# Attention stage: unsplit fp32 probabilities for one key group of the longer query tiles, with the matching buffer and semaphore changes

A Trainium2 kernel in raw Bass, reviewed for correctness before it was run.

## The reference

~~~python
import jax, jax.numpy as jnp
from jax import lax
import numpy as np
D_MODEL = 1024
BATCH = 1
SEQ = 2048
DEPTH = 1
N_META = 16
CONV_WIDTH = 512
CONV_K = 31
N_HEADS = 8
HEAD_DIM = 64
ATTN_WIDTH = N_HEADS * HEAD_DIM
Q_BLOCK = 128
N_GROUPS = 8
EXPERTS_PER_GROUP = 8
N_EXPERTS = N_GROUPS * EXPERTS_PER_GROUP
TOP_K = 2
D_EXPERT = 256
ROW_BLOCK = 256
RMS_EPS = 1e-6
LN_EPS = 1e-5
IN_SPLITS = (2 * CONV_WIDTH, ATTN_WIDTH, ATTN_WIDTH, ATTN_WIDTH, N_HEADS, D_MODEL, D_MODEL)
IN_COLS = sum(IN_SPLITS)
kernel_name = "hybrid_conformer_fox_hmoe_block"
def rmsnorm(x, g):
    xf = x.astype(jnp.float32)
    y = xf * lax.rsqrt(jnp.mean(xf * xf, axis=-1, keepdims=True) + RMS_EPS)
    return (y * g.astype(jnp.float32)).astype(x.dtype)
def layernorm(x, g, b):
    xf = x.astype(jnp.float32)
    mu = jnp.mean(xf, axis=-1, keepdims=True)
    var = jnp.mean(jnp.square(xf - mu), axis=-1, keepdims=True)
    y = (xf - mu) * lax.rsqrt(var + LN_EPS)
    return (y * g.astype(jnp.float32) + b.astype(jnp.float32)).astype(x.dtype)
def conformer_conv(u, dw_w, dw_b, ln_g, ln_b, w_pw, b_pw):
    a = u[..., :CONV_WIDTH] * jax.nn.sigmoid(u[..., CONV_WIDTH:])
    a = lax.conv_general_dilated(a, dw_w[:, None, :], window_strides=(1,),
                                 padding=[(CONV_K - 1, 0)],
                                 dimension_numbers=('NWC', 'WIO', 'NWC'),
                                 feature_group_count=CONV_WIDTH) + dw_b
    a = jax.nn.silu(layernorm(a, ln_g, ln_b))
    return a @ w_pw + b_pw
def forgetting_attention(q, k, v, logf):
    L = q.shape[1]
    c = jnp.cumsum(logf, axis=1).transpose(0, 2, 1)
    scale = HEAD_DIM ** -0.5
    def block(q0, q1):
        t = jnp.arange(q0, q1)
        s = jnp.arange(q1)
        logits = jnp.einsum('bqhd,bkhd->bhqk', q[:, q0:q1], k[:, :q1]).astype(jnp.float32) * scale
        logits = logits + c[:, :, q0:q1, None] - c[:, :, None, :q1]
        logits = jnp.where(s[None, :] <= t[:, None], logits, -jnp.inf)
        p = jax.nn.softmax(logits, axis=-1)
        return jnp.einsum('bhqk,bkhd->bqhd', p.astype(v.dtype), v[:, :q1])
    n_blocks = (L - N_META) // Q_BLOCK
    bounds = [(0, N_META)] + [(N_META + i * Q_BLOCK, N_META + (i + 1) * Q_BLOCK) for i in range(n_blocks)]
    return jnp.concatenate([block(q0, q1) for (q0, q1) in bounds], axis=1)
def hierarchical_moe(xt, w_group, b_group, w_router, b_router, w_gate, w_up, w_down):
    N = xt.shape[0]
    g_logits = (xt @ w_group).astype(jnp.float32) + b_group.astype(jnp.float32)
    g_prob = jax.nn.softmax(g_logits, axis=-1)
    g_idx = jnp.argmax(g_logits, axis=-1).astype(jnp.int32)
    g_w = jnp.take_along_axis(g_prob, g_idx[:, None], axis=1)
    e_logits = ((xt @ w_router).astype(jnp.float32) + b_router.astype(jnp.float32)).reshape(N, N_GROUPS, EXPERTS_PER_GROUP)
    e_logits = jnp.take_along_axis(e_logits, g_idx[:, None, None], axis=1)[:, 0]
    top_l, top_i = lax.top_k(e_logits, TOP_K)
    w = jax.nn.softmax(top_l, axis=-1) * g_w
    A = N * TOP_K
    e_id = (g_idx[:, None] * EXPERTS_PER_GROUP + top_i.astype(jnp.int32)).reshape(A)
    tok = jnp.repeat(jnp.arange(N, dtype=jnp.int32), TOP_K)
    wa = w.reshape(A)
    order = jnp.argsort(e_id)
    se, stok, sw = e_id[order], tok[order], wa[order]
    counts = jnp.zeros((N_EXPERTS,), jnp.int32).at[e_id].add(1)
    start = jnp.cumsum(counts) - counts
    padded = (counts + ROW_BLOCK - 1) // ROW_BLOCK * ROW_BLOCK
    pend = jnp.cumsum(padded)
    pstart = pend - padded
    dest = pstart[se] + jnp.arange(A, dtype=jnp.int32) - start[se]
    n_blocks = -(-A // ROW_BLOCK) + N_EXPERTS
    P = n_blocks * ROW_BLOCK
    buf_tok = jnp.full((P,), N, jnp.int32).at[dest].set(stok)
    buf_w = jnp.zeros((P,), jnp.float32).at[dest].set(sw)
    blk_e = jnp.minimum(jnp.searchsorted(pend, jnp.arange(n_blocks, dtype=jnp.int32) * ROW_BLOCK, side='right'),
                        N_EXPERTS - 1).astype(jnp.int32)
    x_pad = jnp.concatenate([xt, jnp.zeros((1, xt.shape[1]), xt.dtype)], axis=0)
    xin = x_pad[buf_tok].reshape(n_blocks, ROW_BLOCK, xt.shape[1])
    def expert_block(args):
        xb, e = args
        hb = jax.nn.silu(xb @ w_gate[e]) * (xb @ w_up[e])
        return hb @ w_down[e]
    yb = lax.map(expert_block, (xin, blk_e)).reshape(P, xt.shape[1])
    y = yb.astype(jnp.float32) * buf_w[:, None]
    out = jax.ops.segment_sum(y, buf_tok, num_segments=N + 1)[:N]
    return out.astype(xt.dtype)
def setup_inputs(seed: int = 0) -> dict:
    key = jax.random.key(seed)
    ks = jax.random.split(key, 24)
    f32 = jnp.float32
    nrm = lambda k, shape, scale: jax.random.normal(k, shape, f32) * scale
    return {
        "x": nrm(ks[0], (BATCH, SEQ, D_MODEL), 1.0),
        "meta": nrm(ks[1], (N_META, D_MODEL), 1.0),
        "norm1_g": 1.0 + nrm(ks[2], (DEPTH, D_MODEL), 0.02),
        "w_in": nrm(ks[3], (DEPTH, D_MODEL, IN_COLS), D_MODEL ** -0.5),
        "b_in": nrm(ks[4], (DEPTH, IN_COLS), 0.02),
        "dw_w": nrm(ks[5], (DEPTH, CONV_K, CONV_WIDTH), CONV_K ** -0.5),
        "dw_b": nrm(ks[6], (DEPTH, CONV_WIDTH), 0.02),
        "conv_ln_g": 1.0 + nrm(ks[7], (DEPTH, CONV_WIDTH), 0.02),
        "conv_ln_b": nrm(ks[8], (DEPTH, CONV_WIDTH), 0.02),
        "w_conv_out": nrm(ks[9], (DEPTH, CONV_WIDTH, D_MODEL), CONV_WIDTH ** -0.5),
        "b_conv_out": nrm(ks[10], (DEPTH, D_MODEL), 0.02),
        "q_norm_g": 1.0 + nrm(ks[11], (DEPTH, HEAD_DIM), 0.02),
        "k_norm_g": 1.0 + nrm(ks[12], (DEPTH, HEAD_DIM), 0.02),
        "b_forget": jax.random.uniform(ks[13], (DEPTH, N_HEADS), f32, 1.0, 3.0),
        "w_attn_out": nrm(ks[14], (DEPTH, ATTN_WIDTH, D_MODEL), ATTN_WIDTH ** -0.5),
        "w_out": nrm(ks[15], (DEPTH, D_MODEL, D_MODEL), D_MODEL ** -0.5),
        "norm2_g": 1.0 + nrm(ks[16], (DEPTH, D_MODEL), 0.02),
        "w_group": nrm(ks[17], (DEPTH, D_MODEL, N_GROUPS), D_MODEL ** -0.5),
        "b_group": nrm(ks[18], (DEPTH, N_GROUPS), 0.01),
        "w_router": nrm(ks[19], (DEPTH, D_MODEL, N_EXPERTS), D_MODEL ** -0.5),
        "b_router": nrm(ks[20], (DEPTH, N_EXPERTS), 0.01),
        "w_gate": nrm(ks[21], (DEPTH, N_EXPERTS, D_MODEL, D_EXPERT), D_MODEL ** -0.5),
        "w_up": nrm(ks[22], (DEPTH, N_EXPERTS, D_MODEL, D_EXPERT), D_MODEL ** -0.5),
        "w_down": nrm(ks[23], (DEPTH, N_EXPERTS, D_EXPERT, D_MODEL), D_EXPERT ** -0.5),
    }
def reference(x, meta, norm1_g, w_in, b_in, dw_w, dw_b, conv_ln_g, conv_ln_b, w_conv_out, b_conv_out,
              q_norm_g, k_norm_g, b_forget, w_attn_out, w_out, norm2_g, w_group, b_group, w_router,
              b_router, w_gate, w_up, w_down):
    B = x.shape[0]
    h = jnp.concatenate([jnp.broadcast_to(meta[None].astype(x.dtype), (B, N_META, D_MODEL)), x], axis=1)
    L = h.shape[1]
    split_pts = list(np.cumsum(IN_SPLITS)[:-1])
    for l in range(DEPTH):
        xn = rmsnorm(h, norm1_g[l])
        proj = xn @ w_in[l] + b_in[l]
        u_conv, q, k, v, f_logit, gate_c, gate_a = jnp.split(proj, split_pts, axis=-1)
        y_conv = conformer_conv(u_conv, dw_w[l], dw_b[l], conv_ln_g[l], conv_ln_b[l],
                                w_conv_out[l], b_conv_out[l])
        q = rmsnorm(q.reshape(B, L, N_HEADS, HEAD_DIM), q_norm_g[l])
        k = rmsnorm(k.reshape(B, L, N_HEADS, HEAD_DIM), k_norm_g[l])
        v = v.reshape(B, L, N_HEADS, HEAD_DIM)
        logf = jax.nn.log_sigmoid(f_logit.astype(jnp.float32) + b_forget[l].astype(jnp.float32))
        o = forgetting_attention(q, k, v, logf).reshape(B, L, ATTN_WIDTH)
        y_attn = o @ w_attn_out[l]
        merged = jax.nn.sigmoid(gate_c) * y_conv + jax.nn.sigmoid(gate_a) * y_attn
        h = h + merged @ w_out[l]
        hn = rmsnorm(h, norm2_g[l]).reshape(B * L, D_MODEL)
        y_moe = hierarchical_moe(hn, w_group[l], b_group[l], w_router[l], b_router[l],
                                 w_gate[l], w_up[l], w_down[l])
        h = h + y_moe.reshape(B, L, D_MODEL)
    return h[:, N_META:]
_drawn_inputs = setup_inputs
def setup_inputs(seed=0):
    import zlib
    import numpy as np
    out = dict(_drawn_inputs(seed))
    spreads = {}
    factors = {'norm1_g': 3.673,
     'b_in': 2.807,
     'conv_ln_g': 3.786,
     'conv_ln_b': 4.315,
     'b_conv_out': 3.013,
     'q_norm_g': 6.257,
     'k_norm_g': 5.761,
     'norm2_g': 2.751,
     'b_group': 4.077,
     'b_router': 6.298}
    for name, (base, spread) in spreads.items():
        noise = np.random.default_rng([zlib.crc32(name.encode()), seed]).standard_normal(out[name].shape)
        drawn = base * np.exp(spread * noise) if base else spread * noise
        out[name] = __import__('jax').numpy.asarray(drawn.astype(out[name].dtype))
    for name, factor in factors.items():
        out[name] = (out[name] * factor).astype(out[name].dtype)
    return out
~~~

## The kernel before

This version passed the check below.

Parts that the change does not touch are left out, as marked.

~~~python
from contextlib import ExitStack
import concourse.bass as bass
import concourse.mybir as mybir
from concourse.alu_op_type import AluOpType as ALU
F32 = mybir.dt.float32
F32R = mybir.dt.float32r
BF16 = mybir.dt.bfloat16
I32 = mybir.dt.int32
U32 = mybir.dt.uint32
ACT = mybir.ActivationFunctionType
AX = mybir.AxisListType
P = 128
D = 1024
DC = D // P
SEQ = 2048
META = 16
L = META + SEQ
NT = SEQ // P
CW = 512
CT = CW // P
TAPS = 31
HEADS = 8
HD = 64
PAIRS = HEADS // 2
GROUPS = 8
PER_GROUP = 8
EXPERTS = GROUPS * PER_GROUP
DE = 256
RMS_EPS = 1e-6
LN_EPS = 1e-5
PAD = P - META
KT = NT + 1
KCOLS = KT * P
COL_Q = 2 * CW
COL_K = COL_Q + HEADS * HD
COL_V = COL_K + HEADS * HD
COL_F = COL_V + HEADS * HD
COL_G = COL_F + HEADS
CHUNKS = [(0, 412), (412, 412), (824, 412), (1236, 414), (1650, 414)]
XCHUNKS = [(META + 512 * i, 512) for i in range(SEQ // 512)]
TAP_SLOTS = 32
def register_waits(sem):
    passed = {}
    def wait(eng, semaphore, value):
        eng.wait_ge(semaphore, value)
        if not isinstance(value, int):
# ... lines 47 to 49 left out
            eng.sem_inc(passed[key], 1)
    return wait
def raw(ap):
    return ap.bitcast(F32)
def pair_matmuls(pe, out, lhs, rhs, first, last):
# ... lines 55 to 57 left out
def stage_project(nc, x, meta, norm1_g, w_in, b_in, dw_w, dw_b, q_norm_g, k_norm_g, b_forget,
                  conv_d, gate_d, qk_d, v_d, decay_d):
    with ExitStack() as ctx:
        def sb(name, shape, dt=F32):
            return ctx.enter_context(nc.sbuf_tensor("project_" + name, shape, dt))
        def sem(name):
            return nc.alloc_semaphore("project_" + name)
# ... lines 65 to 85 left out
        bank = ctx.enter_context(nc.psum_tensor("project_bank", [P, 8, 512], F32))
# ... lines 87 to 128 left out
        LATER_FIRST = [CHUNKS[i] for i in (1, 2, 3, 0, 4)]
        FRONT_CHUNKS = [LATER_FIRST, LATER_FIRST, XCHUNKS, XCHUNKS, XCHUNKS, XCHUNKS]
        N_FRONT, N_QK, N_V = 6 * CT, 2 * PAIRS, PAIRS
        FRONT_COUNT = [sum(len(c) - 1 for c in FRONT_CHUNKS[:j]) for j in range(7)]
        QK_COUNT = CT * FRONT_COUNT[6]
        V_COUNT = QK_COUNT + 4 * N_QK
        F_COUNT = V_COUNT + 4 * N_V
        XN = [0, 1]
        XIN = [3, 4]
# ... lines 138 to 205 left out
        def _(pool):
# ... lines 207 to 238 left out
            def split_w(n, b, loads, width=P):
# ... lines 240 to 243 left out
                nc.gpsimd.tensor_tensor(w_lo[:, b, :, 0:width], w_raw[:, b, :, 0:width],
                                        raw(w_hi[:, b, :, 0:width]), ALU.subtract).then_inc(w_split, 1)
            with pool.Fori(0, CT) as ct:
                for j in range(6):
# ... lines 248 to 256 left out
        def _(pe):
# ... lines 258 to 261 left out
            def turn_tokens(t, b, rows):
                pe.wait_ge(xn_ready, t + 3)
                pe.wait_ge(xn_lo_ready, t + 1)
                for c in range(DC):
                    m = nc.tensor.transpose(bank[:, 4 + 2 * b + c // 4, (c % 4) * P:(c % 4) * P + rows],
                                            work[0:rows, XN[b], c * P:(c + 1) * P], ident[0:rows, 0:rows])
                m.then_inc(xn_turned, 1)
            def project_rows(b, chunks, i, rows, width=P):
                at, size = chunks[i]
                for c in rows:
                    m = pair_matmuls(nc.tensor, bank[0:width, i, 0:size],
                                     (w_hi[:, b, c, 0:width], w_lo[:, b, c, 0:width]),
                                     (xnT_hi[:, c, at:at + size], xnT_lo[:, c, at:at + size]),
                                     c == 0, c == DC - 1)
                if c == DC - 1:
                    m.then_inc(chunk_done if i < len(chunks) - 1 else tile_done, 1)
            def project(n, b, chunks, uses, width=P, between=None):
                pe.wait_ge(w_split, n + 3)
# ... lines 280 to 287 left out
            BESIDE = {8: (0, range(0, 3)), 9: (0, range(3, 6)), 10: (0, range(6, 8)),
# ... lines 289 to 310 left out
            def pair_tile(it, b):
                def head_sum(g):
                    i, r = g % 5, g % 2
                    size = CHUNKS[i][1]
                    pe.wait_ge(bank_read[i], it * 2 + ((N_FRONT if i < 4 else 2 * CT) + g // 5 + 2))
                    pe.wait_ge(root2_ready, it * 10 + (g + 1))
                    nc.tensor.matmul(bank[:, 5 + r, 0:size], head_ones[:, :], sq[:, r, 0:size],
                                     start=True, stop=True).then_inc(sum_ready, 1)
                first = isinstance(it, int) and it == 0 and b == 0
                project(it * 2 + (N_FRONT + b), b, CHUNKS, (it * 2 + (N_FRONT + b), it * 2 + (2 * CT + b)),
                        between=lambda i: None if first and i == 0 else head_sum(5 * b + i - 1))
                if isinstance(it, int) and it * 2 + b == N_QK - 1:
                    head_sum(9)
            over_pair_tiles(pe, pair_tile)
            with pe.Fori(0, N_V // 2) as it:
                for b in range(2):
                    project(it * 2 + (N_FRONT + N_QK + b), b, CHUNKS,
                            (it * 2 + (N_FRONT + N_QK + b), it * 2 + (2 * CT + N_QK + b)))
                    for i in range(5):
                        pe.wait_ge(bank_read[i], it * 2 + ((N_FRONT if i < 4 else 2 * CT) + N_QK + b + 2))
                    for g in range(5):
                        r = (5 * b + g) % 2
                        pe.wait_ge(v_lo_ready, it * 10 + (5 * b + g + 1))
                        for t in range(4 * g, min(4 * g + 4, KT)):
                            m = nc.tensor.transpose(bank[:, 5 + r, (t % 4) * P:(t % 4 + 1) * P],
                                                    work[:, 0, t * P:(t + 1) * P], ident[:, :])
                        m.then_inc(v_turned, 1)
# ... lines 338 to 340 left out
        def _(act):
# ... lines 342 to 350 left out
            def tokens_hi(t, b, rows):
                wait(act, xn_turned, t + 1)
                col = t * P + META if rows == P else 0
                nc.scalar.activation(xnT_hi[:, :, bass.ds(col, rows)],
                                     bank[:, 4 + 2 * b:6 + 2 * b, :].rearrange("p b (c t) -> p (b c) t", t=P)[:, :, 0:rows],
# ... lines 356 to 388 left out
            def pair_tile(it, b):
# ... lines 390 to 395 left out
                def high_of(g):
                    at, size = CHUNKS[g % 5]
                    wait(act, qn_ready, it * 10 + (g + 1))
                    nc.scalar.activation(work[:, 1 + 2 * (g // 5 % 2), at:at + size].bitcast(F32R),
                                         work[:, 0, at:at + size], ACT.Copy).then_inc(q_hi_ready, 1)
                first = isinstance(it, int) and it * 2 + b == 0
                last = isinstance(it, int) and it * 2 + b == N_QK - 1
                wait(act, qk_stored[b], it * 32 + 16)
                for i, (at, size) in enumerate(CHUNKS):
# ... lines 405 to 457 left out
        def _(dve):
# ... lines 459 to 480 left out
            def tokens_lo(t, b, rows):
                dve.wait_ge(xn_hi_ready, t + 1)
                dst = bass.ds(t * P + META if rows == P else 0, rows)
                nc.vector.tensor_tensor(xnT_lo[:, :, dst],
                                        bank[:, 4 + 2 * b:6 + 2 * b, :].rearrange("p b (c t) -> p (b c) t", t=P)[:, :, 0:rows],
                                        raw(xnT_hi[:, :, dst]), ALU.subtract).then_inc(xn_lo_ready, 1)
            scale_tokens(0, 0, P)
            with dve.Fori(0, NT // 2 - 1) as it:
# ... lines 489 to 499 left out
            for t in range(8):
                nc.vector.tensor_scalar(gain[:, t:t + 1], gain_raw[:, t // 4:t // 4 + 1],
                                        HD ** -0.5 if t < 4 else 1.0, None, ALU.mult).then_inc(setup_step, 1)
            dve.wait_ge(setup_step, 8)
            nc.vector.tensor_tensor(gain_bias[:, :], gain[:, :], bias[:, 8:16], ALU.mult).then_inc(setup_step, 1)
# ... lines 505 to 511 left out
            with dve.Fori(0, CT) as ct:
# ... lines 513 to 518 left out
                for i in range(5):
                    dve.wait_ge(bank_read[i], (ct * 6 if i < 4 else ct * 2) + 3)
                base = ct * (TAP_SLOTS + 1)
                dve.wait_ge(conv_stored, ct * 16 + 16)
# ... lines 523 to 538 left out
            def pair_tile(it, b):
# ... lines 540 to 547 left out
                for i, (at, size) in enumerate(CHUNKS):
# ... lines 549 to 553 left out
                    nc.vector.tensor_tensor(work[:, 0, at:at + size], work[:, 0, at:at + size],
                                            inv_root[:, r, 0:size], ALU.mult).then_inc(qn_ready, 1)
                    if i >= 1 or not (isinstance(it, int) and it * 2 + b == 0):
                        low_of(g - 1)
                if isinstance(it, int) and it * 2 + b == N_QK - 1:
                    low_of(9)
            over_pair_tiles(dve, pair_tile)
# ... lines 561 to 596 left out
def stage_attend(nc, qk_d, v_d, decay_d, o_d, inv_d):
    with ExitStack() as ctx:
        def sb(name, shape, dt=F32):
            return ctx.enter_context(nc.sbuf_tensor("attend_" + name, shape, dt))
        def sem(name):
            return ctx.enter_context(nc.semaphore("attend_" + name))
        wait = register_waits(sem)
        ORDER = [i for j in range(NT // 2) for i in (NT - 1 - j, j)]
        UNITS = 2 * NT
        TILE = [ORDER[u % NT] for u in range(UNITS)]
        N_GROUP = [-(-(i + 2) // 4) for i in TILE]
        FIRST = [sum(N_GROUP[:u]) for u in range(UNITS + 1)]
        PAIR_GROUPS = FIRST[-1]
        AHEAD = 3
        LAG = 2
        BUF = 4
        GROUP = [(u, g) for u in range(UNITS) for g in range(N_GROUP[u])]
        keys = sb("keys", [P, 2, L], F32R)
        q_hi = sb("q_hi", [P, 2, SEQ], F32R)
        q_lo = sb("q_lo", [P, 2, SEQ], F32R)
        values = sb("values", [P, 2, KT, P], F32R)
        decay = sb("decay", [P, 2, L])
        scores = sb("scores", [P, BUF // 2, KCOLS])
        probs = sb("probs", [P, BUF, KCOLS])
        low = sb("low", [P, 4, 5])
        row_sum = sb("row_sum", [P, PAIRS * UNITS])
        inv_sum = sb("inv_sum", [P, PAIRS * UNITS])
        inv_rows = sb("inv_rows", [P, P])
        pT = sb("pT", [P, 3, 4, 2, P], F32R)
        o_raw = sb("o_raw", [P, 2, 512])
        o_sb = sb("o_sb", [P, 2, SEQ])
        ident = sb("ident", [P, P])
        ident16 = sb("ident16", [P, P], BF16)
        mask = sb("mask", [P, P], BF16)
        s_bank = ctx.enter_context(nc.psum_tensor("attend_s_bank", [P, 3, 512], F32))
        t_bank = ctx.enter_context(nc.psum_tensor("attend_t_bank", [P, 3, 512], F32))
        o_bank = ctx.enter_context(nc.psum_tensor("attend_o_bank", [P, 2, 512], F32))
        consts_ready = sem("consts_ready")
        head_loaded = [sem("head_loaded0"), sem("head_loaded1")]
        values_loaded = [sem("values_loaded0"), sem("values_loaded1")]
        s_done = sem("s_done")
        s_read = sem("s_read")
        exp_done = sem("exp_done")
        turned = sem("turned")
        hi_done = sem("hi_done")
        lo_done = sem("lo_done")
        pv_done = sem("pv_done")
        o_read = sem("o_read")
        o_added = sem("o_added")
        inv_done = sem("inv_done")
        o_stored = [sem("o_stored0"), sem("o_stored1")]
        inv_stored = sem("inv_stored")
        block = ctx.enter_context(nc.Block())
        def before(it, j):
            return it * PAIR_GROUPS + (max(0, j - 2) + 1)
        def over_pairs(eng, start, pair):
            start()
            with eng.Fori(0, PAIRS - 1) as it:
                pair(it, True)
            pair(PAIRS - 1, False)
        def later(it, u, ahead, more):
            if u + ahead < UNITS:
                return it, u + ahead
            return (it + 1, u + ahead - UNITS) if more else (it, None)
        def columns(u, g):
            a = max(PAD, 512 * g)
            e = min(512 * (g + 1), (TILE[u] + 2) * P)
            return a, e, a - 512 * g, e - 512 * g
        @block.sync
        def _(sp):
            def load_head(it, h):
                wait(sp, o_read, it * 16 + (8 * h + 8))
                rows = slice(h * HD, (h + 1) * HD)
                for half in range(2):
                    part = slice(half * HD, (half + 1) * HD)
                    sp.dma_start(raw(keys[part, h, :]), qk_d[it + PAIRS, half, rows, :])\
                      .then_inc(head_loaded[h], 16)
                    sp.dma_start(raw(q_hi[part, h, :]), qk_d[it, 0, rows, META:L])\
                      .then_inc(head_loaded[h], 16)
                    sp.dma_start(raw(q_lo[part, h, :]), qk_d[it, 1, rows, META:L])\
                      .then_inc(head_loaded[h], 16)
                sp.dma_start(decay[:, h, :], decay_d[bass.ds(it * 2 + h, 1), :].to_broadcast([P, L]))\
                  .then_inc(head_loaded[h], 16)
                sp.dma_start(raw(values[:, h, :, :]),
                             v_d[it].rearrange("p (t h n) -> p h t n", h=2, n=P)[:, h])\
                  .then_inc(values_loaded[h], 16)
# ... lines 683 to 686 left out
        def _(pool):
# ... lines 688 to 701 left out
            with pool.Fori(0, PAIRS) as it:
                for u in range(UNITS):
                    h, m = u // NT, u // 2
                    if u % 2 == 0:
                        wait(pool, o_read, it * 16 + (m + 17))
                    i = TILE[u]
                    r = o_raw[:, m % 2, 2 * P * (u % 2):2 * P * (u % 2 + 1)]
                    nc.gpsimd.tensor_tensor(o_sb[:, h, i * P:(i + 1) * P], r[:, 0:P], r[:, P:2 * P],
# ... lines 710 to 717 left out
            wait(pool, inv_stored, 16)
        @block.tensor
        def _(pe):
            pe.sem_inc(turned, 1)
            pe.sem_inc(pv_done, 1)
            pe.wait_ge(consts_ready, 6)
            def score(it, u, g):
                h, j = u // NT, FIRST[u] + g
                if u % NT == 0 and g == 0:
                    pe.wait_ge(head_loaded[h], it * 112 + 112)
                pe.wait_ge(s_read, before(it, j))
                a, e, ba, be = columns(u, g)
                out = s_bank[:, j % 3, ba:be]
                qs = slice(TILE[u] * P, TILE[u] * P + P)
                nc.tensor.matmul(out, q_hi[:, h, qs], keys[:, h, a - PAD:e - PAD], start=True, stop=False)
                if g == N_GROUP[u] - 1:
                    nc.tensor.matmul(s_bank[:, j % 3, be - P:be], ident16[:, :], mask[:, :],
                                     start=False, stop=False)
                nc.tensor.matmul(out, q_lo[:, h, qs], keys[:, h, a - PAD:e - PAD],
                                 start=False, stop=True).then_inc(s_done, 1)
            def turn(it, u, g):
                j = FIRST[u] + g
                if g == 0:
                    pe.wait_ge(exp_done, it * UNITS + (u + 3))
                pe.wait_ge(lo_done, before(it, j))
                for t in range(4 * g, min(4 * g + 4, TILE[u] + 2)):
                    m = nc.tensor.transpose(t_bank[:, j % 3, (t % 4) * P:(t % 4 + 1) * P],
                                            probs[:, u % BUF, t * P:(t + 1) * P], ident[:, :])
                m.then_inc(turned, 1)
            def times_values(it, u, g):
                h, j = u // NT, FIRST[u] + g
                if u % NT == 0 and g == 0:
                    pe.wait_ge(values_loaded[h], it * 16 + 16)
                if u % 2 == 0 and g == 0:
                    pe.wait_ge(o_read, it * 16 + (u // 2 + 15))
                pe.wait_ge(lo_done, it * PAIR_GROUPS + (j + 2))
                out = o_bank[:, (u // 2) % 2, (u % 2) * 2 * P:(u % 2 + 1) * 2 * P]
                last = TILE[u] + 1
                for t in range(4 * g, min(4 * g + 4, last + 1)):
                    m = nc.tensor.matmul(out, values[:, h, t, :],
                                         pT[:, j % 3, t % 4].rearrange("p k q -> p (k q)"),
                                         start=t == 0, stop=t == last)
                m.then_inc(pv_done, 1)
            def start():
                for u in range(AHEAD):
                    for g in range(N_GROUP[u]):
                        score(0, u, g)
            def pair(it, more):
                for j, (u, g) in enumerate(GROUP):
                    to, next_u = later(it, u, AHEAD, more)
                    if next_u is not None and g < N_GROUP[next_u]:
                        score(to, next_u, g)
                    turn(it, u, g)
                    if next_u is not None and g == N_GROUP[u] - 1:
                        for rest in range(g + 1, N_GROUP[next_u]):
                            score(to, next_u, rest)
                    if j >= LAG:
                        times_values(it, *GROUP[j - LAG])
                for j in range(PAIR_GROUPS - LAG, PAIR_GROUPS):
                    times_values(it, *GROUP[j])
            over_pairs(pe, start, pair)
            pe.wait_ge(inv_done, 1)
            pe.wait_ge(lo_done, PAIRS * PAIR_GROUPS + 1)
            nc.tensor.transpose(t_bank[:, 0, 0:P], inv_sum[:, :], ident[:, :]).then_inc(inv_done, 1)
        @block.scalar
        def _(act):
            act.sem_inc(exp_done, 2)
            act.sem_inc(o_read, 16)
            wait(act, consts_ready, 6)
            def exponentials(it, u):
                last = N_GROUP[u] - 1
                act.wait_ge(s_read, it * PAIR_GROUPS + (FIRST[u + 1] + 1))
                if u >= BUF:
                    wait(act, turned, it * PAIR_GROUPS + (FIRST[u - BUF + 1] + 1))
                elif u >= 2 or isinstance(it, int):
                    wait(act, turned, it * PAIR_GROUPS + 1)
                else:
                    wait(act, turned, it * PAIR_GROUPS + (FIRST[UNITS + u - BUF + 1] - PAIR_GROUPS + 1))
                e = (TILE[u] + 2) * P
                nc.scalar.activation(probs[:, u % BUF, PAD:e], scores[:, u % 2, PAD:e], ACT.Exp,
                                     bias=low[:, u % 4, last:last + 1], scale=-1.0,
                                     accum_out=row_sum[:, bass.ds(it * UNITS + (u // NT * NT + TILE[u]), 1)]).then_inc(exp_done, 1)
            def high(it, u, g):
                j = FIRST[u] + g
                n = min(4, TILE[u] + 2 - 4 * g)
                act.wait_ge(pv_done, before(it, j))
                wait(act, turned, it * PAIR_GROUPS + (j + 2))
                nc.scalar.activation(pT[:, j % 3, 0:n, 0, :],
                                     t_bank[:, j % 3, 0:n * P].rearrange("p (t q) -> p t q", q=P), ACT.Copy)\
                  .then_inc(hi_done, 1)
            def take_output(it, m):
                act.wait_ge(o_added, it * UNITS + (2 * m + 2))
                wait(act, pv_done, it * PAIR_GROUPS + (FIRST[2 * m + 2] + 1))
                nc.scalar.activation(o_raw[:, m % 2, :], o_bank[:, m % 2, :], ACT.Copy).then_inc(o_read, 1)
            def start():
                exponentials(0, 0)
                exponentials(0, 1)
            def pair(it, more):
                for u, g in GROUP:
                    high(it, u, g)
                    to, next_u = later(it, u, 2, more)
                    if g == N_GROUP[u] // 2 and next_u is not None:
                        exponentials(to, next_u)
                    if g == 0 and u % 2 == 1 and u >= 3:
                        take_output(it, (u - 3) // 2)
                take_output(it, UNITS // 2 - 1)
            over_pairs(act, start, pair)
        @block.vector
        def _(dve):
            dve.sem_inc(s_read, 1)
            dve.sem_inc(lo_done, 1)
            def take_scores(it, u, g):
                h, j = u // NT, FIRST[u] + g
                if u % NT == 0 and g == 0:
                    dve.wait_ge(head_loaded[h], it * 112 + 112)
                if g == 0:
                    dve.wait_ge(exp_done, it * UNITS + (u + 1))
                else:
                    dve.wait_ge(s_read, it * PAIR_GROUPS + (j + 1))
                wait(dve, s_done, it * PAIR_GROUPS + (j + 1))
                a, e, ba, be = columns(u, g)
                nc.vector.tensor_tensor_reduce(scores[:, u % 2, a:e], s_bank[:, j % 3, ba:be],
                                               decay[:, h, a - PAD:e - PAD], -1.0,
                                               low[:, u % 4, g - 1:g] if g else 1e38,
                                               ALU.add, ALU.min, low[:, u % 4, g:g + 1]).then_inc(s_read, 1)
            def low_part(it, u, g):
                j = FIRST[u] + g
                n = min(4, TILE[u] + 2 - 4 * g)
                dve.wait_ge(hi_done, it * PAIR_GROUPS + (j + 1))
                nc.vector.tensor_tensor(pT[:, j % 3, 0:n, 1, :],
                                        t_bank[:, j % 3, 0:n * P].rearrange("p (t q) -> p t q", q=P),
                                        raw(pT[:, j % 3, 0:n, 0, :]), ALU.subtract).then_inc(lo_done, 1)
            def start():
                for u in range(AHEAD):
                    for g in range(N_GROUP[u]):
                        take_scores(0, u, g)
            def pair(it, more):
                for u, g in GROUP:
                    to, next_u = later(it, u, AHEAD, more)
                    if next_u is not None and g < N_GROUP[next_u]:
                        take_scores(to, next_u, g)
                    low_part(it, u, g)
                    if next_u is not None and g == N_GROUP[u] - 1:
                        for rest in range(g + 1, N_GROUP[next_u]):
                            take_scores(to, next_u, rest)
            over_pairs(dve, start, pair)
            dve.wait_ge(exp_done, PAIRS * UNITS + 2)
            nc.vector.reciprocal(inv_sum[:, :], row_sum[:, :]).then_inc(inv_done, 1)
            dve.wait_ge(inv_done, 2)
            nc.vector.tensor_copy(inv_rows[:, :], t_bank[:, 0, 0:P]).then_inc(inv_done, 1)
def stage_merge(nc, conv_ln_g, conv_ln_b, w_conv_out, b_conv_out, w_attn_out,
                conv_d, gate_d, o_d, inv_d, merged_d):
    TC = SEQ // 512
    W_CHUNKS = 2 * CT
    with ExitStack() as ctx:
        def sb(name, shape, dt=F32):
            return ctx.enter_context(nc.sbuf_tensor("merge_" + name, shape, dt))
        def sem(name):
            return ctx.enter_context(nc.semaphore("merge_" + name))
# ... lines 877 to 897 left out
        stat_bank = ctx.enter_context(nc.psum_tensor("merge_stat_bank", [P, 2, 512], F32))
        y_bank = ctx.enter_context(nc.psum_tensor("merge_y_bank", [P, 2, 2, 512], F32))
# ... lines 900 to 932 left out
        def prepare_heads(eng, c, piece):
# ... lines 934 to 943 left out
            elif step == 2:
                m = eng.activation(in_hi[:, c & 1, d, :], o_top[:, s, :], ACT.Copy)
            else:
                m = eng.tensor_tensor(in_lo[:, c & 1, d, :], o_top[:, s, :], raw(in_hi[:, c & 1, d, :]),
                                      ALU.subtract)
            m.then_inc(o_step, 1)
        @block.sync
        def _(sp):
# ... lines 952 to 977 left out
            for k in range(W_CHUNKS):
                w, c = (w_conv_out, k) if k < CT else (w_attn_out, k - CT)
                if k >= 2:
                    wait(sp, w_ready, k - 1)
# ... lines 982 to 994 left out
            def chunk(c, next_chunks):
                for t in range(DC):
# ... lines 997 to 999 left out
                    elif next_chunks >= 1:
                        load_gates(c + 1, t + 2 - DC)
                    if t == 5 and next_chunks == 2:
                        load_conv(c + 2)
                if next_chunks == 2:
# ... lines 1005 to 1012 left out
        def _(pool):
# ... lines 1014 to 1027 left out
            over_chunks(pool, prepare, product)
        @block.tensor
        def _(pe):
            pe.wait_ge(consts_ready, 2)
            def prepare(c, piece):
# ... lines 1033 to 1035 left out
                elif piece == 2:
                    pe.wait_ge(squared, c + 1)
                    src, done = conv, var_done
                else:
                    return
                for t in range(CT):
                    m = nc.tensor.matmul(stat_bank[:, piece // 2, :], mean_w[:, :], src[:, t, :],
                                         start=t == 0, stop=t == CT - 1)
                m.then_inc(done, 1)
            def product(c, t):
# ... lines 1046 to 1048 left out
                for k in range(2):
                    if t == 0 and k == 1:
                        pe.wait_ge(w_ready, W_CHUNKS)
                        pe.wait_ge(o_step, c * 8 + 16)
                    pe.wait_ge(y_taken, c * (2 * DC) + (2 * t + k + 1))
                    for i in range(CT):
                        r = k * CT + i
                        cols = slice(t * P, (t + 1) * P)
                        m = pair_matmuls(nc.tensor, y_bank[:, t % 2, k, :], (w_hi[:, r, cols], w_lo[:, r, cols]),
                                         (in_hi[:, c & 1, r, :], in_lo[:, c & 1, r, :]), i == 0, i == CT - 1)
                    m.then_inc(y_done, 1)
# ... lines 1060 to 1063 left out
        def _(act):
# ... lines 1065 to 1098 left out
            for k, pieces in ((1, (1,)), (2, (2,)), (3, (4,)), (4, ()), (5, ()), (6, ()), (7, (5,))):
                high(k)
                for piece in pieces:
                    prepare(0, piece, overlapped=False)
            for piece in (4, 5):
                prepare_heads(act, 0, piece)
            over_chunks(act, prepare, product)
        @block.vector
        def _(dve):
            dve.sem_inc(s_lo_ready, 1)
            dve.sem_inc(y_taken, 4)
            def low(k):
                wait(dve, w_hi_ready, k + 1)
                nc.vector.tensor_tensor(w_lo[:, k, :], w_raw[:, k % 2, :], raw(w_hi[:, k, :]), ALU.subtract)\
                  .then_inc(w_ready, 1)
            wait(dve, param_loaded, 48)
            def over_channels(ap):
                return ap.rearrange("p (o n) -> p o n", o=1).to_broadcast([P, CT, 512])
            def prepare(c, piece, overlapped=True):
                if piece == 0:
# ... lines 1119 to 1128 left out
                elif piece == 5:
                    wait(dve, s_hi_ready, c + 1)
                    nc.vector.tensor_tensor(in_lo[:, c & 1, 0:CT, :], conv[:, :, :],
                                            raw(in_hi[:, c & 1, 0:CT, :]), ALU.subtract).then_inc(s_lo_ready, 1)
                if overlapped:
                    for heads_piece in {1: (0, 1), 2: (2,), 3: (3,)}.get(piece, ()):
# ... lines 1135 to 1150 left out
            for k, piece in ((1, 0), (2, 2), (3, 3)):
                low(k)
                prepare(0, piece, overlapped=False)
            for piece in range(4):
                prepare_heads(dve, 0, piece)
            for k in range(4, W_CHUNKS):
                low(k)
            prepare(0, 5, overlapped=False)
            over_chunks(dve, prepare, product)
EMPTY = 1 << 24
MORE_JOBS = 32
def expert_of(n):
    return n % GROUPS * PER_GROUP + n // GROUPS
def stage_route(nc, x, norm2_g, w_out, w_group, b_group, w_router, b_router,
                merged_d, out, hn_d, table_d, jobs_d, first_weights):
    CHUNK = 4
    NC = NT // CHUNK
    R = GROUPS + EXPERTS
    with ExitStack() as ctx:
        def sb(name, shape, dt=F32):
            return ctx.enter_context(nc.sbuf_tensor("route_" + name, shape, dt))
        def sem(name):
            return ctx.enter_context(nc.semaphore("route_" + name))
# ... lines 1174 to 1222 left out
        h_bank = ctx.enter_context(nc.psum_tensor("route_h_bank", [P, 2, 2, 512], F32))
        t_bank = ctx.enter_context(nc.psum_tensor("route_t_bank", [P, 2, 512], F32))
        r_bank = ctx.enter_context(nc.psum_tensor("route_r_bank", [P, 512], F32))
        s_bank = ctx.enter_context(nc.psum_tensor("route_s_bank", [P, 512], F32))
# ... lines 1227 to 1262 left out
        STEPS, EXP_STEP = 32, 21
# ... lines 1264 to 1283 left out
        def _(sp):
            def load_tile(n, b):
                wait(sp, h_ready, n + 1)
                sp.dma_start(raw(m_hi[:, b, :, :]), merged_d[n, :, :, 0, :]).then_inc(in_loaded[b], 16)
                sp.dma_start(raw(m_lo[:, b, :, :]), merged_d[n, :, :, 1, :]).then_inc(in_loaded[b], 16)
                sp.dma_start(x_sb[:, b, :], x_tiles[n]).then_inc(in_loaded[b], 16)
            for k in range(DC):
# ... lines 1291 to 1454 left out
        def _(dve):
# ... lines 1456 to 1466 left out
            def lower(c, j):
                n = c * CHUNK + j
                wait(dve, hn_hi_ready, n + 1)
                nc.vector.tensor_tensor(hnT_lo[:, :, j * P:(j + 1) * P],
                                        t_bank[:, :, :].rearrange("p b (c t) -> p (b c) t", t=P),
                                        raw(hnT_hi[:, :, j * P:(j + 1) * P]), ALU.subtract).then_inc(hn_lo_ready, 1)
            def tile(c, j):
                n = c * CHUNK + j
# ... lines 1475 to 1501 left out
            def choose(c):
# ... lines 1503 to 1509 left out
                e = lambda i: eight[:, i, :, :]
                def first_max(values, top, mark):
                    step(v.tensor_reduce(top, values, AX.X, ALU.max))
                    step(v.tensor_tensor(e(9), values, wide(top), ALU.is_equal))
# ... lines 1514 to 1612 left out
class ExpertWeights:
    def __init__(self, ctx, nc, w_gate, w_up, w_down):
        self.sources = w_gate, w_up, w_down
        self.gate_up = ctx.enter_context(nc.sbuf_tensor("weights_gate_up", [P, 2, 2, DC, DE], F32))
        self.down = ctx.enter_context(nc.sbuf_tensor("weights_down", [P, 2, DE // P, D], F32))
        self.gate_up_loaded = [ctx.enter_context(nc.semaphore(f"weights_gate_up_loaded{b}")) for b in range(2)]
        self.down_loaded = [ctx.enter_context(nc.semaphore(f"weights_down_loaded{b}")) for b in range(2)]
# ... lines 1620 to 1626 left out
def stage_experts(nc, weights, hn_d, table_d, jobs_d, out):
    HC = DE // P
    KH = DC // 2
    LISTS = 8
    with ExitStack() as ctx:
        def sb(name, shape, dt=F32):
            return ctx.enter_context(nc.sbuf_tensor("experts_" + name, shape, dt))
        def sem(name):
            return ctx.enter_context(nc.semaphore("experts_" + name))
# ... lines 1636 to 1656 left out
        gu_bank = ctx.enter_context(nc.psum_tensor("experts_gu_bank", [P, 2, 512], F32))
        x_bank = ctx.enter_context(nc.psum_tensor("experts_x_bank", [P, 2, 512], F32))
        y_bank = ctx.enter_context(nc.psum_tensor("experts_y_bank", [P, 2, 2, 512], F32))
# ... lines 1660 to 1771 left out
        def _(pool):
# ... lines 1773 to 1781 left out
            def gather(n, b):
                wait(pool, index_ready, n + 1)
                wait(pool, x_turned, n + 1)
                pool.indirect_dma_start(
                    out=rows[:, b, :], out_offset=None, in_=hn_d,
                    in_offset=bass.IndirectOffsetOnAxis(ap=from_row[:, b:b + 1], axis=0),
                    bounds_check=SEQ - 1, oob_is_err=False).then_inc(rows_loaded[b], 16)
            def gather_sofar(n, b):
                wait(pool, sofar_row_ready, n + 1)
                wait(pool, y_ready, n + 1)
                pool.indirect_dma_start(
                    out=sofar[:, b, :], out_offset=None, in_=out,
                    in_offset=bass.IndirectOffsetOnAxis(ap=sofar_row[:, b:b + 1], axis=0),
                    bounds_check=SEQ - 1, oob_is_err=False).then_inc(sofar_loaded[b], 16)
            def scatter(n, b):
                wait(pool, y_ready, n + 3)
                pool.indirect_dma_start(
                    out=out, out_offset=bass.IndirectOffsetOnAxis(ap=to_row[:, b, 0:1], axis=0),
                    in_=y_sb[:, b, :], in_offset=None,
                    bounds_check=SEQ - 1, oob_is_err=False).then_inc(y_scattered[b], 16)
            def scattered(b, q):
                wait(pool, y_scattered[b], q * 16 + 16)
# ... lines 1804 to 1941 left out
        def _(dve):
# ... lines 1943 to 1948 left out
            def lower_gate_up(n, b, half):
                wait(dve, gu_hi_ready, n * 2 + (1 + half))
                cut = slice(KH * half, KH * (half + 1))
                nc.vector.tensor_tensor(gu_lo[:, b, :, cut, :], gu_raw[:, b, :, cut, :],
                                        raw(gu_hi[:, b, :, cut, :]), ALU.subtract).then_inc(gu_lo_ready, 1)
            def lower_x(n, b):
                wait(dve, x_hi_ready, n + 1)
                nc.vector.tensor_tensor(xT_lo[:, b, :, :], x_bank[:, :, :].rearrange("p k (c t) -> p (k c) t", t=P),
                                        raw(xT_hi[:, b, :, :]), ALU.subtract).then_inc(x_lo_ready, 1)
            def take_x(n, b):
                wait(dve, x_turned, n + 3)
# ... lines 1960 to 2018 left out
def hybrid_block(nc, x, meta, norm1_g, w_in, b_in, dw_w, dw_b, conv_ln_g, conv_ln_b, w_conv_out, b_conv_out,
                 q_norm_g, k_norm_g, b_forget, w_attn_out, w_out, norm2_g, w_group, b_group, w_router,
                 b_router, w_gate, w_up, w_down, out):
    def scratch(name, shape, dt=F32):
        return nc.dram_tensor(name, shape, dt)[:]
# ... lines 2024 to 2045 left out
_INS = ["x", "meta", "norm1_g", "w_in", "b_in", "dw_w", "dw_b", "conv_ln_g", "conv_ln_b", "w_conv_out",
        "b_conv_out", "q_norm_g", "k_norm_g", "b_forget", "w_attn_out", "w_out", "norm2_g", "w_group",
        "b_group", "w_router", "b_router", "w_gate", "w_up", "w_down"]
_OUTS = [((1, SEQ, D), "float32")]
def kernel(**inputs):
# ... lines 2051 to 2056 left out
    for name in _INS:
        a = _np.ascontiguousarray(inputs[name])
        arrays[f"in_{name}_dram"] = a
        args.append(nc.dram_tensor(f"in_{name}_dram", a.shape, _mybir.dt.from_np(a.dtype), kind="ExternalInput").ap())
    for i, (shape, dtype) in enumerate(_OUTS):
        dt = _mybir.dt.from_np(_np.dtype(dtype))
        args.append(nc.dram_tensor(f"out_{i}_dram", shape, dt, kind="ExternalOutput").ap())
# ... lines 2064 to 2068 left out
~~~

## The change

For query tiles with more than eight key blocks, the second key group no longer splits its transposed probabilities into a high and a low float32r part. ScalarE copies that group from PSUM into a new fp32 buffer, `pT_plain`, and TensorE multiplies it by the values in plain fp32, adding into the high half of the output columns. VectorE skips its subtraction for those groups and only keeps the `lo_done` count in step. TensorE waits on `hi_done` where the group's last reader is now ScalarE, so some work moves from VectorE to TensorE.

~~~diff
--- before.py
+++ after.py
@@ -622,8 +622,9 @@
         row_sum = sb("row_sum", [P, PAIRS * UNITS])
         inv_sum = sb("inv_sum", [P, PAIRS * UNITS])
         inv_rows = sb("inv_rows", [P, P])
         pT = sb("pT", [P, 3, 4, 2, P], F32R)
+        pT_plain = sb("pT_plain", [P, 3, 4, P])
         o_raw = sb("o_raw", [P, 2, 512])
         o_sb = sb("o_sb", [P, 2, SEQ])
         ident = sb("ident", [P, P])
         ident16 = sb("ident16", [P, P], BF16)
@@ -653,8 +654,10 @@
             start()
             with eng.Fori(0, PAIRS - 1) as it:
                 pair(it, True)
             pair(PAIRS - 1, False)
+        def plain(u, g):
+            return g == 1 and TILE[u] + 2 > 8
         def later(it, u, ahead, more):
             if u + ahead < UNITS:
                 return it, u + ahead
             return (it + 1, u + ahead - UNITS) if more else (it, None)
@@ -739,8 +742,10 @@
                 j = FIRST[u] + g
                 if g == 0:
                     pe.wait_ge(exp_done, it * UNITS + (u + 3))
                 pe.wait_ge(lo_done, before(it, j))
+                if j >= 3 and plain(*GROUP[j - 3]):
+                    pe.wait_ge(hi_done, it * PAIR_GROUPS + (j - 2))
                 for t in range(4 * g, min(4 * g + 4, TILE[u] + 2)):
                     m = nc.tensor.transpose(t_bank[:, j % 3, (t % 4) * P:(t % 4 + 1) * P],
                                             probs[:, u % BUF, t * P:(t + 1) * P], ident[:, :])
                 m.then_inc(turned, 1)
@@ -749,11 +754,18 @@
                 if u % NT == 0 and g == 0:
                     pe.wait_ge(values_loaded[h], it * 16 + 16)
                 if u % 2 == 0 and g == 0:
                     pe.wait_ge(o_read, it * 16 + (u // 2 + 15))
-                pe.wait_ge(lo_done, it * PAIR_GROUPS + (j + 2))
                 out = o_bank[:, (u // 2) % 2, (u % 2) * 2 * P:(u % 2 + 1) * 2 * P]
                 last = TILE[u] + 1
+                if plain(u, g):
+                    pe.wait_ge(hi_done, it * PAIR_GROUPS + (j + 1))
+                    for t in range(4 * g, 4 * g + 4):
+                        m = nc.tensor.matmul(out[:, 0:P], raw(values[:, h, t, :]), pT_plain[:, j % 3, t % 4, :],
+                                             start=False, stop=False)
+                    m.then_inc(pv_done, 1)
+                    return
+                pe.wait_ge(lo_done, it * PAIR_GROUPS + (j + 2))
                 for t in range(4 * g, min(4 * g + 4, last + 1)):
                     m = nc.tensor.matmul(out, values[:, h, t, :],
                                          pT[:, j % 3, t % 4].rearrange("p k q -> p (k q)"),
                                          start=t == 0, stop=t == last)
@@ -801,9 +813,9 @@
                 j = FIRST[u] + g
                 n = min(4, TILE[u] + 2 - 4 * g)
                 act.wait_ge(pv_done, before(it, j))
                 wait(act, turned, it * PAIR_GROUPS + (j + 2))
-                nc.scalar.activation(pT[:, j % 3, 0:n, 0, :],
+                nc.scalar.activation(pT_plain[:, j % 3, 0:n, :] if plain(u, g) else pT[:, j % 3, 0:n, 0, :],
                                      t_bank[:, j % 3, 0:n * P].rearrange("p (t q) -> p t q", q=P), ACT.Copy)\
                   .then_inc(hi_done, 1)
             def take_output(it, m):
                 act.wait_ge(o_added, it * UNITS + (2 * m + 2))
@@ -842,8 +854,11 @@
                                                ALU.add, ALU.min, low[:, u % 4, g:g + 1]).then_inc(s_read, 1)
             def low_part(it, u, g):
                 j = FIRST[u] + g
                 n = min(4, TILE[u] + 2 - 4 * g)
+                if plain(u, g):
+                    dve.sem_inc(lo_done, 1)
+                    return
                 dve.wait_ge(hi_done, it * PAIR_GROUPS + (j + 1))
                 nc.vector.tensor_tensor(pT[:, j % 3, 0:n, 1, :],
                                         t_bank[:, j % 3, 0:n * P].rearrange("p (t q) -> p t q", q=P),
                                         raw(pT[:, j % 3, 0:n, 0, :]), ALU.subtract).then_inc(lo_done, 1)
~~~

## The check

The check is the build for the chip, then a run in the instruction-level simulator with its race detector on. The run must end, and the outputs must be finite and agree with the reference within bounds. The ways it can end:

A. it passes
B. a data race: two accesses to the same memory (SBUF, PSUM or DRAM) that nothing orders, a PSUM bank conflict among them
C. a semaphore race: a wait that different increments can meet, or an increment or clear that is not ordered with a wait and can change what the wait sees
D. deadlock or hang: instructions wait on each other for ever, whether the build finds the cycle, the simulator stops, or the run times out
E. NaN or inf turns up in an output or on the way
F. wrong values: finite, but they differ from the reference by more than the check allows
G. a read of memory that was never written or still holds another tile's data, or an access out of bounds
H. the build refuses the kernel: no space, an operand or instruction that the hardware rules do not allow, or a check of the builder such as low-precision accumulation
I. the chip stops the program with an error

## The review, before the run

**1. `lo_done` (least trusted).** Until now every increment after the initial one came from a `tensor_tensor` on its completion: `ALU.subtract).then_inc(lo_done, 1)`. For a plain group VectorE now runs `dve.sem_inc(lo_done, 1)` and returns. That is a sequencer operation. The Trainium skill's PSUM page says the sequencer waits only for earlier instructions to be dispatched, so such an increment can fire while an engine instruction is still in flight.

Take pair 0, unit 0: TILE 15, five groups, group 1 plain.
- The start value is 1.
- `low_part(0,0)` waits for `hi_done` ≥ 1 and issues its subtraction.
- The next unit is u=3, TILE 1, with `N_GROUP` 1, so no `take_scores` comes before `low_part(0,1)`. The `sem_inc` follows the subtraction directly.
- `lo_done` can become 2 through that `sem_inc` while the subtraction still runs.
- `times_values` for j=0 waits for `it * PAIR_GROUPS + (j + 2)` = 2 and then reads both halves of `pT[:, 0]`. Either increment meets this wait, and only one of them means the low half is written.
- `turn` for j=3 also waits for `before(it, 3)` = 2 before it overwrites `t_bank[:, 0]`, which that subtraction reads. The added `hi_done` wait does not apply, because group j−3 = 0 is not plain.

Where a `take_scores(next_u, 1)` does stand between, its waits do not help. `s_read` covers `take_scores(next_u, 0)`, issued before the subtraction. `s_done` covers scores that PE issues without having seen that low part. The pattern recurs at every unit with TILE ≥ 7. The old `dve.sem_inc` calls in this stage's vector block were safe because they came before any engine work there.

**2. `t_bank` reuse after a plain group.** `turn` adds `pe.wait_ge(hi_done, it * PAIR_GROUPS + (j - 2))`, which covers `high` of j−3. Across pairs, PAIR_GROUPS = 88. The plain group j=86 sits in bank 2, which the next pair's j=2 reuses. That turn needs all 88 increments, including the low part of j=87, which waited for `hi_done` ≥ 88 of its pair. Safe.

**3. `pT_plain`.** ACT writes it after `act.wait_ge(pv_done, before(it, j))`, so the matmuls of j−3 and earlier have finished. PE reads it after `hi_done` ≥ `it*88 + j + 1`. Four blocks are written and four read, since a plain group is always full. Safe, and no unwritten bytes are read.

**4. Counts.** `hi_done`, `turned`, `pv_done` and `lo_done` still gain 88 per pair. The final `PAIRS * PAIR_GROUPS + 1` wait still adds up. The fault is in the order of the increments, not the total.

**5. Deadlock.** `high(j)` needs `turn(j)` and the matmuls of j−3, which PE issues before `times_values(j)` at iteration j+2. There is no new cycle.

**6. Accumulation.** Group 1 is never first or last, because TILE + 2 > 8 gives at least three groups. `start=False, stop=False` into `out[:, 0:P]` lands on columns already opened by t=0. `score` already accumulates another dtype over a sub-range of an open group, with `ident16` and `mask`. The values columns hold the same stationary data as before, and the pool still adds both column halves, so the full probability in the first half gives the same sum. Precision does not fall.

**7. Types and space.** `raw(values…)` and `pT_plain` are both F32. The new tile costs 6144 bytes per partition, taking this stage from about 171 to 177 thousand bytes. It fits in 208 KiB if nothing large is held outside the stage.

The doubt left is how the simulator orders a sequencer increment after an engine instruction on the same queue. If it treats them as FIFO, the change passes. If it notices only the memory, the report is a data race on `pT` or `t_bank`. A check on semaphores meets the ambiguous wait first.

Chances: A 27%, B 16%, C 49%, D 2%, E 1%, F 2%, G 1%, H 2%, I 0%.
Forecast: C.

## The result

The version failed with a semaphore race.

~~~text
SemaphoreRace: PE (I-5483) waits for semaphore $110 attend_lo_done >= 2, which can be met by DVE (I-9424) (incremented it to 2) and also by DVE (I-9425) (incremented it to 3): on hardware the wait may pass after either.
~~~

## The repair

A later version passed the same check. Against the failing version:

~~~diff
--- before.py
+++ after.py
@@ -651,18 +651,21 @@
         def before(it, j):
             return it * PAIR_GROUPS + (max(0, j - 2) + 1)
         def over_pairs(eng, start, pair):
             start()
             with eng.Fori(0, PAIRS - 1) as it:
                 pair(it, True)
             pair(PAIRS - 1, False)
         def plain(u, g):
             return g == 1 and TILE[u] + 2 > 8
+        LOWS = [sum(not plain(*GROUP[i]) for i in range(j)) for j in range(PAIR_GROUPS + 1)]
+        def lows(it, j):
+            return it * LOWS[PAIR_GROUPS] + (LOWS[max(0, j)] + 1)
         def later(it, u, ahead, more):
             if u + ahead < UNITS:
                 return it, u + ahead
             return (it + 1, u + ahead - UNITS) if more else (it, None)
         def columns(u, g):
             a = max(PAD, 512 * g)
             e = min(512 * (g + 1), (TILE[u] + 2) * P)
             return a, e, a - 512 * g, e - 512 * g
         @block.sync
@@ -736,21 +739,22 @@
                 if g == N_GROUP[u] - 1:
                     nc.tensor.matmul(s_bank[:, j % 3, be - P:be], ident16[:, :], mask[:, :],
                                      start=False, stop=False)
                 nc.tensor.matmul(out, q_lo[:, h, qs], keys[:, h, a - PAD:e - PAD],
                                  start=False, stop=True).then_inc(s_done, 1)
             def turn(it, u, g):
                 j = FIRST[u] + g
                 if g == 0:
                     pe.wait_ge(exp_done, it * UNITS + (u + 3))
-                pe.wait_ge(lo_done, before(it, j))
                 if j >= 3 and plain(*GROUP[j - 3]):
                     pe.wait_ge(hi_done, it * PAIR_GROUPS + (j - 2))
+                else:
+                    pe.wait_ge(lo_done, lows(it, j - 2))
                 for t in range(4 * g, min(4 * g + 4, TILE[u] + 2)):
                     m = nc.tensor.transpose(t_bank[:, j % 3, (t % 4) * P:(t % 4 + 1) * P],
                                             probs[:, u % BUF, t * P:(t + 1) * P], ident[:, :])
                 m.then_inc(turned, 1)
             def times_values(it, u, g):
                 h, j = u // NT, FIRST[u] + g
                 if u % NT == 0 and g == 0:
                     pe.wait_ge(values_loaded[h], it * 16 + 16)
                 if u % 2 == 0 and g == 0:
@@ -758,19 +762,19 @@
                 out = o_bank[:, (u // 2) % 2, (u % 2) * 2 * P:(u % 2 + 1) * 2 * P]
                 last = TILE[u] + 1
                 if plain(u, g):
                     pe.wait_ge(hi_done, it * PAIR_GROUPS + (j + 1))
                     for t in range(4 * g, 4 * g + 4):
                         m = nc.tensor.matmul(out[:, 0:P], raw(values[:, h, t, :]), pT_plain[:, j % 3, t % 4, :],
                                              start=False, stop=False)
                     m.then_inc(pv_done, 1)
                     return
-                pe.wait_ge(lo_done, it * PAIR_GROUPS + (j + 2))
+                pe.wait_ge(lo_done, lows(it, j + 1))
                 for t in range(4 * g, min(4 * g + 4, last + 1)):
                     m = nc.tensor.matmul(out, values[:, h, t, :],
                                          pT[:, j % 3, t % 4].rearrange("p k q -> p (k q)"),
                                          start=t == 0, stop=t == last)
                 m.then_inc(pv_done, 1)
             def start():
                 for u in range(AHEAD):
                     for g in range(N_GROUP[u]):
                         score(0, u, g)
@@ -783,19 +787,19 @@
                     if next_u is not None and g == N_GROUP[u] - 1:
                         for rest in range(g + 1, N_GROUP[next_u]):
                             score(to, next_u, rest)
                     if j >= LAG:
                         times_values(it, *GROUP[j - LAG])
                 for j in range(PAIR_GROUPS - LAG, PAIR_GROUPS):
                     times_values(it, *GROUP[j])
             over_pairs(pe, start, pair)
             pe.wait_ge(inv_done, 1)
-            pe.wait_ge(lo_done, PAIRS * PAIR_GROUPS + 1)
+            pe.wait_ge(lo_done, lows(PAIRS, 0))
             nc.tensor.transpose(t_bank[:, 0, 0:P], inv_sum[:, :], ident[:, :]).then_inc(inv_done, 1)
         @block.scalar
         def _(act):
             act.sem_inc(exp_done, 2)
             act.sem_inc(o_read, 16)
             wait(act, consts_ready, 6)
             def exponentials(it, u):
                 last = N_GROUP[u] - 1
                 act.wait_ge(s_read, it * PAIR_GROUPS + (FIRST[u + 1] + 1))
@@ -850,19 +854,18 @@
                 a, e, ba, be = columns(u, g)
                 nc.vector.tensor_tensor_reduce(scores[:, u % 2, a:e], s_bank[:, j % 3, ba:be],
                                                decay[:, h, a - PAD:e - PAD], -1.0,
                                                low[:, u % 4, g - 1:g] if g else 1e38,
                                                ALU.add, ALU.min, low[:, u % 4, g:g + 1]).then_inc(s_read, 1)
             def low_part(it, u, g):
                 j = FIRST[u] + g
                 n = min(4, TILE[u] + 2 - 4 * g)
                 if plain(u, g):
-                    dve.sem_inc(lo_done, 1)
                     return
                 dve.wait_ge(hi_done, it * PAIR_GROUPS + (j + 1))
                 nc.vector.tensor_tensor(pT[:, j % 3, 0:n, 1, :],
                                         t_bank[:, j % 3, 0:n * P].rearrange("p (t q) -> p t q", q=P),
                                         raw(pT[:, j % 3, 0:n, 0, :]), ALU.subtract).then_inc(lo_done, 1)
             def start():
                 for u in range(AHEAD):
                     for g in range(N_GROUP[u]):
                         take_scores(0, u, g)
~~~

## Which parts matter

Each of these was run through the same check:

- only the part of the repair at lines 660 to 660 (from `def later(it, u, ahead, more):`) of the failing version: failed with a semaphore race, as before
- only the part of the repair at lines 859 to 859 (from `dve.sem_inc(lo_done, 1)`) of the failing version: deadlocked ("DeadlockException: Deadlock detected! / simulate(): machine quiescent with 21 timeline(s) still parked — deadlock: /   core 0 I-5163: parked on SemWait { wait: SyncWait { sync_type: semaphore, id: 112, ant_name: Some("attend_o_read"), wait_mode: sem_ge_reg, wait_value: None, wait_reg: Some("SP_tmp_5160") }, receive_overhead_ns: 0 }")
- the repair without its part at lines 745 to 748 (from `pe.wait_ge(lo_done, before(it, j))`) of the failing version: deadlocked ("DeadlockException: Deadlock detected! / simulate(): machine quiescent with 15 timeline(s) still parked — deadlock: /   core 0 I-5163: parked on SemWait { wait: SyncWait { sync_type: semaphore, id: 112, ant_name: Some("attend_o_read"), wait_mode: sem_ge_reg, wait_value: None, wait_reg: Some("SP_tmp_5160") }, receive_overhead_ns: 0 }")
- the repair without its part at lines 767 to 767 (from `pe.wait_ge(lo_done, it * PAIR_GROUPS + (j + 2))`) of the failing version: deadlocked ("DeadlockException: Deadlock detected! / simulate(): machine quiescent with 13 timeline(s) still parked — deadlock: /   core 0 I-5163: parked on SemWait { wait: SyncWait { sync_type: semaphore, id: 112, ant_name: Some("attend_o_read"), wait_mode: sem_ge_reg, wait_value: None, wait_reg: Some("SP_tmp_5160") }, receive_overhead_ns: 0 }")
- the repair without its part at lines 792 to 792 (from `pe.wait_ge(lo_done, PAIRS * PAIR_GROUPS + 1)`) of the failing version: deadlocked ("DeadlockException: Deadlock detected! / simulate(): machine quiescent with 8 timeline(s) still parked — deadlock: /   core 0 I-10653: parked on SemWait { wait: SyncWait { sync_type: semaphore, id: 114, ant_name: Some("attend_inv_done"), wait_mode: sem_ge_imm, wait_value: Some(2), wait_reg: None }, receive_overhead_ns: 7 }")
- the repair without its part at lines 859 to 859 (from `dve.sem_inc(lo_done, 1)`) of the failing version: failed with a semaphore race, as before

## Why

**The fault.** In the changed `low_part`, a plain group runs `dve.sem_inc(lo_done, 1)` and returns. Every other group raises `lo_done` on completion of its subtraction, through `.then_inc(lo_done, 1)`. The semaphore therefore has two kinds of increment from one engine. The plain one is a semaphore operation that nothing ties to the end of the subtraction before it.

**The arithmetic of the message.** VectorE first raises `lo_done` to 1 with `dve.sem_inc(lo_done, 1)`. In pair 0, unit 0 has TILE 15, so 17 key blocks and five groups, and its group 1 is plain.

`low_part(0, 0)` brings the count to 2. At the next step `next_u` is 3. TILE[3] is 1 and `N_GROUP[3]` is 1, so no `take_scores` comes before `low_part(0, 1)`, which brings the count to 3. This matches the adjacent DVE instructions in the message, I-9424 and I-9425.

Two PE waits in pair 0 ask for 2. In code order the first is in `times_values` for j=0: `it * PAIR_GROUPS + (j + 2)`. The second is in `turn` for j=3, through `before(it, 3)`. If the plain increment lands first, the wait passes while the low half of `pT[:, 0]` is still being written and `t_bank[:, 0]` is still being read. The message does not say which of the two is I-5483.

**What the repair does.** It deletes the plain increment, so after the initial one only a finished subtraction raises `lo_done`. Each pair has 88 groups, 18 of them plain (TILE 7 to 15, nine tiles for each of two heads). `lo_done` now gains 70 per pair, and every wait must count that way.

- `lows(it, j + 1)` in `times_values` counts the subtractions up to group j.
- `lows(it, j - 2)` in `turn` counts them up to group j-3.
- `lows(PAIRS, 0)` is 281, where the old final wait asked for 353.

**What the part runs decide.** Keeping the `sem_inc` with everything else repaired still gave a semaphore race. Adding only the definitions, which nothing then uses, also left it. So within this repair deleting the `sem_inc` is needed to end the race, and renumbering alone does not end it.

Deleting it alone deadlocked. By hand count, plain groups stand at j=1, 7 and 12 of pair 0. `times_values` for j=10 then waits for 12, which needs the eleventh subtraction, the one of group 13. That subtraction needs `high` of group 13, which needs `turn` of group 13. PE issues that turn later than the wait it is stuck on. The printed waiter, on `attend_o_read`, is only one of the 21 parked.

Leaving the old count in `turn` or in `times_values` also deadlocked. Leaving the old final wait deadlocked too: 353 is never reached, so PE never issues the transpose that raises `inv_done` to 2. The message names a wait on `attend_inv_done` for 2, and the shown line with that value is `dve.wait_ge(inv_done, 2)`.

**Cure, not silence.** Each wait on `lo_done` that the repair leaves is met by completion of the work it guards. For a turn three groups after a plain one, the guard is `hi_done`, from the ScalarE copy that was the bank's last reader. `pT_plain`, the plain fp32 matmuls and the ScalarE copy are the same in the passing version, so they have no part in the fault.

**Not settled.** No run shows whether putting the `lo_done` wait of `turn` under `else` is needed for itself, since that part also carries the renumbering. It is not run whether the failing version would also give a data race or wrong values. Another possible cure, such as VectorE waiting on `lo_done` before its `sem_inc`, is not run either.

## On a chip

Yes, it could do harm. The Trainium skill's PSUM page says semaphore operations run on the sequencer, which waits only for earlier instructions to be dispatched, so the increment can land while the subtraction runs. By the code, TensorE could then multiply with an old or half-written low part, or transpose into a `t_bank` bank that VectorE is reading, which the same page describes as a collision error with wrong data; no chip run is shown.

## The review in hindsight

The review named the cause and the right letter. The deciding step was to compare the two ways `lo_done` is raised. It then checked that nothing stands between them at the first plain group: "so no `take_scores` comes before `low_part(0,1)`. The `sem_inc` follows the subtraction directly." From there it derived the value 2 that the tool printed, and named both PE waits that ask for it.

It also separated order from totals with "The fault is in the order of the increments, not the total", which fits the run that kept the `sem_inc` with the other parts of the repair and still raced.

The doubt it left, whether the simulator orders a sequencer increment after an engine instruction on the same queue, is answered by the result as far as the check goes: it does not count the two as ordered. Its clearances of `pT_plain`, the `hi_done` wait, the accumulation and the space are consistent with the repaired version, which keeps all of these and passes. Its claim that the pattern recurs at every unit with TILE ≥ 7 is not tested by any run.

## What to carry to other kernels

When a change skips some of an engine's work but keeps the count in step with a bare semaphore increment, check whether earlier work on that engine raises the same semaphore on completion. The bare increment may overtake it, and a wait can then be met by either. The repair here counts only the work that completes. When doing so, renumber every wait on that semaphore, the final one included, and check that each buffer the skipped work touched still has a wait on its real last reader, as `hi_done` does here. The part runs show that dropping the increment with any one of those waits left on the old count deadlocks.
